# A change to a kernel

A Trainium2 kernel in raw Bass. Each change is traced through the code before it is run; then its result is given, and at the end why.

## The inputs

From the reference program:

~~~python
D_MODEL = 1024
BATCH = 1
SEQ = 512
DEPTH = 1
DEC_BATCH = 8
DEC_SEQ = 8
PAST_LEN = 4096
PAGE_SIZE = 128
H_M = 4
DH_M = D_MODEL // (2 * H_M)
W_M = H_M * DH_M
H_F = 8
DH_F = D_MODEL // (2 * H_F)
W_F = H_F * DH_F
D_MIX = W_M + W_F
N_IN = 4 * W_M + 2 * H_M + 3 * W_F + H_F
D_FF = -(-8 * D_MODEL // (3 * 256)) * 256
CHUNK = 128
Q_BLOCK = 128
FOX_F_BIAS = 4.0
EPS = 1e-6
kernel_name = 'hymba_mlstm_fox_decode_step'
_drawn_inputs = setup_inputs
def setup_inputs(seed: int = 0) -> dict:
    key = jax.random.key(seed)
    ks = jax.random.split(key, 24)
    n_pages = PAST_LEN // PAGE_SIZE
    n_pool = (DEC_BATCH * n_pages * 5) // 4
    nrm = lambda kk, shape, s=1.0: s * jax.random.normal(kk, shape, jnp.float32)
    return {
        'x_prompt': nrm(ks[0], (BATCH, SEQ, D_MODEL)),
        'x_sample': nrm(ks[1], (DEC_BATCH, DEC_SEQ, D_MODEL)),
        'cache_fox_k': nrm(ks[2], (DEPTH, n_pool, PAGE_SIZE, H_F, DH_F)),
        'cache_fox_v': nrm(ks[3], (DEPTH, n_pool, PAGE_SIZE, H_F, DH_F)),
        'cache_fox_logf': jax.nn.log_sigmoid(nrm(ks[4], (DEPTH, n_pool, PAGE_SIZE, H_F)) + FOX_F_BIAS),
        'page_table': jax.random.permutation(ks[5], n_pool)[: DEC_BATCH * n_pages].reshape(DEC_BATCH, n_pages).astype(jnp.int32),
        'state_mlstm_C': nrm(ks[6], (DEPTH, DEC_BATCH, H_M, DH_M, DH_M), 0.5),
        'state_mlstm_n': nrm(ks[7], (DEPTH, DEC_BATCH, H_M, DH_M), 0.5),
        'state_mlstm_m': nrm(ks[8], (DEPTH, DEC_BATCH, H_M)),
        'norm_mix_g': 1.0 + nrm(ks[9], (DEPTH, D_MODEL), 0.01),
        'w_in': nrm(ks[10], (DEPTH, D_MODEL, N_IN), D_MODEL ** -0.5),
        'b_m_igate': nrm(ks[11], (DEPTH, H_M), 0.1),
        'b_m_fgate': jnp.linspace(3.0, 6.0, H_M)[None, :] + nrm(ks[12], (DEPTH, H_M), 0.1),
        'b_f_fgate': FOX_F_BIAS + nrm(ks[13], (DEPTH, H_F), 0.1),
        'mlstm_head_g': 1.0 + nrm(ks[14], (DEPTH, W_M), 0.01),
        'w_out': nrm(ks[15], (DEPTH, D_MIX, D_MODEL), D_MIX ** -0.5),
        'norm_ffn_g': 1.0 + nrm(ks[16], (DEPTH, D_MODEL), 0.01),
        'w_gate': nrm(ks[17], (DEPTH, D_MODEL, D_FF), D_MODEL ** -0.5),
        'w_up': nrm(ks[18], (DEPTH, D_MODEL, D_FF), D_MODEL ** -0.5),
        'w_down': nrm(ks[19], (DEPTH, D_FF, D_MODEL), D_FF ** -0.5),
        'norm_final_g': 1.0 + nrm(ks[20], (D_MODEL,), 0.01),
    }
def setup_inputs(seed=0):
    import zlib
    import numpy as np
    out = dict(_drawn_inputs(seed))
    spreads = {}
    factors = {'cache_fox_logf': 3.644,
     'norm_mix_g': 2.931,
     'mlstm_head_g': 8.0,
     'norm_ffn_g': 8.0,
     'norm_final_g': 5.872}
    for name, (base, spread) in spreads.items():
        noise = np.random.default_rng([zlib.crc32(name.encode()), seed]).standard_normal(out[name].shape)
        drawn = base * np.exp(spread * noise) if base else spread * noise
        out[name] = jnp.asarray(drawn.astype(out[name].dtype))
    for name, factor in factors.items():
        out[name] = (out[name] * factor).astype(out[name].dtype)
    return out
~~~

## The kernel

This version passes the check below. Parts that the changes do not touch are left out, as marked.

~~~python
from contextlib import ExitStack
import numpy as np
import concourse.bass as bass
from concourse import mybir
F32 = mybir.dt.float32
F32R = mybir.dt.float32r
I32 = mybir.dt.int32
ALU = mybir.AluOpType
ACT = mybir.ActivationFunctionType
AX = mybir.AxisListType
P = 128
D = 1024
KT = D // P
SEQ, DB, DS = 512, 8, 8
NS = DB * DS
T = SEQ + NS
TH = T // 2
ST = SEQ // P
HM, DM = 4, 128
HF, DF = 8, 64
NJ = HF // 2
DFF = 2816
FT = DFF // P
PAGES, PAGE = 32, 128
PC = 4
NCH = PAGES // PC
CH = NCH + 1
PAST = PAGES * PAGE
EPS = 1e-6
NEG = -1e30
ROWS_F, ROWS_FF = 32, 64
GR = ROWS_FF + HF
QM, KM, VM, OM, QF, KF, VF = 0, 4, 8, 12, 16, 20, 24
NT_IN = 28
WT = KT * P
WSLOT = 2 * WT
ROUNDS = (12, 10)
U0_OUT = NT_IN
U0_FF = NT_IN + KT
H_AT, X_AT, W_AT = 0, 2 * KT * T, 3 * KT * T
PT_AT = W_AT + 6 * WT
ROWS_AT = PT_AT + NT_IN * T
ACT_AT = W_AT + 6 * WSLOT
STAGE_AT = ACT_AT + 2 * ROUNDS[0] * T
ARENA = STAGE_AT + 2 * T + 448
HALF, OTHER_HALF = range(0, PC // 2), range(PC // 2, PC)
OUT_EARLY = 7
# ... lines 48 to 80 left out
WIDE_COLS = 3 * P + NS + DB + DB * NS + 2 * P + NS
ROW_COLS = HM * P + HF * P + NS + 2 * T
def build(nc, A):
    ctx = ExitStack()
    with ctx:
        def sb(name, shape, dt=F32):
            return ctx.enter_context(nc.sbuf_tensor(name, shape, dt))
        def sem(name):
            return ctx.enter_context(nc.semaphore(name))
        PS = ctx.enter_context(nc.psum_tensor("PS", [P, 8, 512], F32))
# ... lines 91 to 93 left out
        epsc = sb("epsc", [P, 1])
# ... lines 95 to 102 left out
        ones = wide[:, o:o + P]; o += P
# ... lines 104 to 119 left out
        wg = sb("wg", [P, KT, GR])
# ... lines 121 to 145 left out
        def take(words):
            at[0] += words
            assert at[0] <= ARENA, at[0]
            return arena[:, at[0] - words:at[0]]
        def rounded(name, words):
            at[0] += words
            assert at[0] <= ARENA, at[0]
            return nc.alloc_sbuf_tensor_at(name, [P, words], F32R, offset=base + 4 * (at[0] - words))[:, :]
        at[0] = H_AT
        h_hi = rounded("h_hi", KT * T).rearrange("p (k t) -> p k t", k=KT)
        h_lo = rounded("h_lo", KT * T).rearrange("p (k t) -> p k t", k=KT)
# ... lines 157 to 159 left out
        xT = take(KT * T).rearrange("p (k t) -> p k t", k=KT)
        mixT = xT
        at[0] = W_AT
        w_raw_in = [take(WT) for _ in range(2)]
        w_hi_in = [rounded(f"w_hi_in{i}", WT) for i in range(2)]
        w_lo_in = [rounded(f"w_lo_in{i}", WT) for i in range(2)]
        assert at[0] == PT_AT
        PT = take(NT_IN * T).rearrange("p (n t) -> p n t", n=NT_IN)
# ... lines 168 to 174 left out
        sq = take(2 * T).rearrange("p (a t) -> p a t", a=2)
        rb = take(T)
# ... lines 177 to 215 left out
        bias = [take(PAST) for _ in range(2)]
        at[0] = W_AT
        w_raw = [take(WSLOT) for _ in range(2)]
        w_hi = [rounded(f"w_hi{i}", WSLOT) for i in range(2)]
        w_lo = [rounded(f"w_lo{i}", WSLOT) for i in range(2)]
        assert at[0] == ACT_AT
        act_hi = rounded("act_hi", ROUNDS[0] * T).rearrange("p (n t) -> p n t", n=ROUNDS[0])
        act_lo = rounded("act_lo", ROUNDS[0] * T).rearrange("p (n t) -> p n t", n=ROUNDS[0])
        stage = take(2 * T).rearrange("p (a t) -> p a t", a=2)
        bscr = nc.dram_tensor("bias_scratch", [DB, HF, PAST], F32, kind="Internal").ap()
        names = """const_in x_in x_again small_in state_in idx_in lg_in w_in0 w_in1
            k_in0 k_in1 k_in2 k_in3 k_first0 k_first1 k_first2 k_first3
            v_last0 v_last1 v_last2 v_last3 v_in0 v_in1 v_in2 v_in3 bias_in0 bias_in1 bias_out out_dma zeroed
            sq_ready sq_used root_done rinv_done h_ready
# ... lines 230 to 236 left out
            sum_read sum_ready pv_done o_ready ot_done ot_evac
            y_ready y_out passed""".split()
        S = {n: sem(n) for n in names}
        w_in = [S["w_in0"], S["w_in1"]]
        k_in = [S[f"k_in{i}"] for i in range(4)]
        v_in = [S[f"v_in{i}"] for i in range(4)]
        k_first = [S[f"k_first{i}"] for i in range(4)]
        v_last = [S[f"v_last{i}"] for i in range(4)]
        bias_in = [S["bias_in0"], S["bias_in1"]]
        def pair(b):
            return PS[:, b:b + 2, 0:TH]
        def halves(ap):
            return ap.rearrange("p (a t) -> p a t", a=2)
        def stepped(ap, offset, dims):
            return bass.AP(ap.tensor, ap.offset + offset, [ap.ap[0], *dims])
        def hold_here(eng):
            eng.sem_inc(S["passed"], 1)
        def pages(eng, ring, sems, cache, b, c, part=range(PC)):
            hold_here(eng)
            slot = c % 4
            for g in part:
                pg = eng.value_load(ptab[0:1, bass.ds(b * PAGES + c * PC + g, 1)], min_val=0,
                                    max_val=A["npool"] - 1)
                dst = ring[slot][:, g]
                if cache is A["K"]:
                    dst = dst.rearrange("p j k -> p (j k)")
                eng.dma_start(dst, cache[bass.ds(pg, 1), :, :].rearrange("a p n -> p (a n)"))\
                   .then_inc(sems[slot], 16)
        blk = ctx.enter_context(nc.Block())
        @blk.sync
        def _(sp):
            sp.dma_start(xT[:, :, :], A["x"]).then_inc(S["x_in"], 16)
            sp.dma_start(wide[:, :], A["wide"]).then_inc(S["const_in"], 16)
            sp.dma_start(rowc[:, :], A["rows"]).then_inc(S["const_in"], 16)
            sp.dma_start(gains[:, :], A["gains"]).then_inc(S["const_in"], 16)
            sp.dma_start(wg[:, :, :], A["wgate"]).then_inc(S["small_in"], 16)
            sp.dma_start(gbias[:, :], A["gbias"]).then_inc(S["small_in"], 16)
            sp.dma_start(ptab[:, :], A["ptab"]).then_inc(S["small_in"], 16)
            sp.dma_start(mst[:, :], A["m"]).then_inc(S["small_in"], 16)
            sp.dma_start(nst[:, :, :], A["n"]).then_inc(S["small_in"], 16)
            def stream(slots, src, n, words, u0):
                def load(i, s):
                    v = i * 2 + (u0 + s - 1)
                    if not (isinstance(i, int) and v < 1):
                        sp.wait_ge(S["wl_ready"], v)
                    a = src[i * 2 + s] if isinstance(i, int) else \
                        src[bass.ds(i * 2 + s, 1), :, :].rearrange("a p n -> p (a n)")
                    sp.dma_start(slots[s][:, 0:words], a).then_inc(w_in[s], 16)
                for s in range(2):
                    load(0, s)
                with sp.Fori(1, n // 2) as i:
                    for s in range(2):
                        load(i, s)
            stream(w_raw_in, A["win"], NT_IN, WT, 0)
            sp.wait_ge(S["unit_done"], NT_IN)
            sp.dma_start(ctm[:, :, :, :], A["C"]).then_inc(S["state_in"], 16)
            def load_keys(b, c):
                if c >= 4:
                    sp.wait_ge(S["sc_done"], b * CH + c - 3)
                elif not (isinstance(b, int) and b == 0):
                    sp.wait_ge(S["sc_done"], (b - 1) * CH + c + 5)
                pages(sp, kring, k_in, A["K"], b, c, HALF if isinstance(b, int) and b == 0 else range(PC))
            def load_bias(b, par, wait):
                if wait:
                    sp.wait_ge(S["sc_evac"], (b - 1) * CH)
                for h in range(HF):
                    src = bass.AP(bscr.tensor, b * (HF * PAST) + h * PAST, [[0, DS], [1, PAST]])
                    sp.dma_start(bias[par][h * DS:(h + 1) * DS, :], src).then_inc(bias_in[par], 16)
            sp.wait_ge(S["small_in"], 5 * 16)
            sp.wait_ge(S["bias_out"], 8 * 16)
# ... lines 307 to 315 left out
            def batch(b, next_par):
                for c in range(NCH):
                    load_keys(b, c)
                    if c == 3 and next_par is not None:
                        load_bias(b + 1, next_par, True)
# ... lines 321 to 326 left out
            for c in range(NCH):
                sp.wait_ge(S["pv_done"], (DB - 1) * CH + c - 3 if c >= 4 else (DB - 2) * CH + c + 5)
                pages(sp, vring, v_last, A["V"], DB - 1, c, OTHER_HALF)
            sp.wait_ge(S["pv_done"], DB * CH)
            stream(w_raw, A["wout"], KT, WT, U0_OUT)
            sp.wait_ge(S["mixed"], KT)
            sp.dma_start(xT[:, :, :], A["x"]).then_inc(S["x_again"], 16)
            u0 = U0_FF
            for r, n in enumerate(ROUNDS):
                stream(w_raw, A[f"wgu{r}"], n, 2 * WT, u0)
                stream(w_raw, A[f"wdown{r}"], KT, n * P, u0 + n)
                u0 += n + KT
            sp.wait_ge(S["y_ready"], KT)
            sp.dma_start(A["o_y"], y[:, :, :]).then_inc(S["y_out"], 16)
            sp.wait_ge(S["y_out"], 16)
        @blk.gpsimd
        def _(pool):
            nc.gpsimd.memset(epsc[:, :], EPS).then_inc(S["zeroed"], 1)
            nc.gpsimd.memset(ca[:, :], 0.0).then_inc(S["zeroed"], 1)
            nc.gpsimd.memset(qbd[:, :, :, :], 0.0).then_inc(S["zeroed"], 1)
            pool.dma_start(pidx[:, :], A["pidx"]).then_inc(S["idx_in"], 16)
            pool.wait_ge(S["idx_in"], 16)
            pool.wait_ge(S["nh_ready"], KT)
            for half in range(2):
                nc.gpsimd.indirect_dma_start(
                    lg[:, half, :, :].rearrange("p h k -> p (h k)"), None, A["logf"],
                    bass.IndirectOffsetOnAxis(ap=pidx[:, half:half + 1], axis=0)).then_inc(S["lg_in"], 16)
            def split_low(i, s, raw, hi, lo, words, u0):
                u = i * 2 + (u0 + s)
                pool.wait_ge(S["wh_ready"], u + 1)
                nc.gpsimd.tensor_tensor(lo[s][:, 0:words], raw[s][:, 0:words], hi[s][:, 0:words].bitcast(F32),
                                        ALU.subtract).then_inc(S["wl_ready"], 1)
            def split_lows(n, raw, hi, lo, words, u0):
                with pool.Fori(0, n // 2) as i:
                    for s in range(2):
                        split_low(i, s, raw, hi, lo, words, u0)
            split_lows(NT_IN, w_raw_in, w_hi_in, w_lo_in, WT, 0)
            pool.wait_ge(S["page_done"], 1)
            for b in range(DB):
                pool.dma_start(bscr[b].rearrange("h (g k) -> g h k", g=PAGES),
# ... lines 367 to 369 left out
            pool.dma_start(A["o_m"], mout[:, :]).then_inc(S["out_dma"], 16)
            pool.wait_ge(S["tile_evac"], NT_IN)
            pool.dma_start(A["o_kf"], PT[:, KF:KF + NJ, :]).then_inc(S["out_dma"], 16)
            pool.dma_start(A["o_vf"], PT[:, VF:VF + NJ, :]).then_inc(S["out_dma"], 16)
# ... lines 374 to 379 left out
            def queries(b, par):
                if not (isinstance(b, int) and b < 2):
                    pool.wait_ge(S["sc_done"], (b - 1) * CH)
                for p2 in range(2):
                    rows = slice(p2 * DF, p2 * DF + DF)
                    dst = stepped(qbd[rows, par, :, :], p2 * DS, [[NS + 2 * DS, NJ], [1, DS]])
                    nc.gpsimd.tensor_copy(dst, qf_new[rows, :, bass.ds(b * DS, DS)]).then_inc(S["q_ready"], 1)
# ... lines 387 to 396 left out
            def batch(b, par):
                for c in range(NCH):
                    if c >= 4:
                        pool.wait_ge(S["pv_done"], b * CH + c - 3)
                    elif not (isinstance(b, int) and b == 0):
                        pool.wait_ge(S["pv_done"], (b - 1) * CH + c + 5)
                    pages(pool, vring, v_in, A["V"], b, c, HALF if isinstance(b, int) and b == DB - 1 else range(PC))
                    if c == 2 and par is not None:
                        queries(b + 2, par)
# ... lines 406 to 419 left out
        def _(act):
            a = nc.scalar
            def root(n):
                act.wait_ge(S["sq_used"], KT * (n + 1))
                a.activation(halves(rb[:, :]), pair(0), ACT.Sqrt, bias=epsc[:, 0:1], scale=1.0 / D)\
                    .then_inc(S["root_done"], 1)
            act.wait_ge(S["zeroed"], 2)
            root(0)
            def split_high(u, s, raw, hi, words, first=False):
                act.wait_ge(w_in[s], (u - s) * 8 + 16)
                if not first:
                    act.wait_ge(S["unit_done"], u - 1)
                    act.wait_ge(S["wl_ready"], u - 1)
                a.copy(hi[s][:, 0:words], raw[s][:, 0:words]).then_inc(S["wh_ready"], 1)
            def normalised(n):
                for kt in range(KT):
                    act.wait_ge(S["nh_ready"], n * KT + kt + 1)
                    a.copy(h_hi[:, kt, :], sq[:, kt % 2, :]).then_inc(S["nhi_ready"], 1)
            split_high(0, 0, w_raw_in, w_hi_in, WT, True)
            split_high(1, 1, w_raw_in, w_hi_in, WT, True)
# ... lines 440 to 444 left out
            def projected(i, ahead):
                for t in range(4):
                    u = i * 4 + t
                    if t < ahead:
                        split_high(u + 2, t % 2, w_raw_in, w_hi_in, WT)
                    act.wait_ge(S["unit_done"], u + 1)
                    dst = PT[:, bass.ds(u, 1), :].rearrange("p a (g t) -> p (a g) t", g=2)
                    a.copy(dst, pair(2 * t)).then_inc(S["tile_evac"], 1)
# ... lines 453 to 455 left out
            act.wait_ge(S["tile_evac"], NT_IN)
# ... lines 457 to 501 left out
            def fox_biases(h):
                act.wait_ge(S["fb_done"], h + 1)
                if h:
                    act.wait_ge(S["f_max"], ST * h)
                a.copy(ncb, PS[:, 0, :]).then_inc(S["fb_evac"], 1)
# ... lines 507 to 574 left out
            def split_highs(n, words, u0):
                with act.Fori(0, n // 2) as i:
                    for s in range(2):
                        split_high(i * 2 + (u0 + s), s, w_raw, w_hi, words)
# ... lines 579 to 585 left out
                def hidden(i, ahead, u0=u0, f0=f0):
                    for t in range(2):
                        m = i * 2 + t
                        if ahead:
                            split_high(m + (u0 + 2), t, w_raw, w_hi, 2 * WT)
                        act.wait_ge(S["gate_done"], m + (f0 + 1))
                        if not (f0 == 0 and isinstance(i, int) and i == 0):
                            act.wait_ge(S["act_done"], m + (f0 - 1))
                        a.activation(halves(stage[:, t, :]), pair(4 * t), ACT.Silu).then_inc(S["silu_done"], 1)
                        act.wait_ge(S["act_ready"], m + (f0 + 1))
                        a.copy(act_hi[:, bass.ds(m, 1), :].rearrange("p a t -> p (a t)"), stage[:, t, :])\
                            .then_inc(S["act_hi_done"], 1)
# ... lines 598 to 608 left out
        @blk.vector
        def _(dve):
            v = nc.vector
            def norm(n, highs):
                for kt in range(KT):
                    u = n * KT + kt
                    if u >= 2:
                        dve.wait_ge(S["sq_used"], u - 1)
                    v.tensor_tensor(sq[:, kt % 2, :], xT[:, kt, :], xT[:, kt, :], ALU.mult)\
                        .then_inc(S["sq_ready"], 1)
                dve.wait_ge(S["root_done"], n + 1)
                v.reciprocal(rb, rb).then_inc(S["rinv_done"], 1)
                dve.wait_ge(S["rinv_done"], n + 1)
                def scaled(kt, out, done):
                    v.scalar_tensor_tensor(out=out, in0=xT[:, kt, :],
                                           scalar=gains[:, n * KT + kt:n * KT + kt + 1],
                                           in1=rb, op0=ALU.mult, op1=ALU.mult).then_inc(S[done], 1)
                def low_half(kt):
                    dve.wait_ge(S["nhi_ready"], highs + kt + 1)
                    v.tensor_tensor(h_lo[:, kt, :], sq[:, kt % 2, :], h_hi[:, kt, :].bitcast(F32), ALU.subtract)\
                        .then_inc(S["h_ready"], 1)
                if n == 2:
                    for kt in range(KT):
                        scaled(kt, y[:, kt, :], "y_ready")
                    return
                for kt in range(KT):
                    if kt >= 2:
                        low_half(kt - 2)
                        dve.wait_ge(S["h_ready"], n * KT + kt - 1)
                        if n == 0:
                            dve.wait_ge(S["wg_used"], kt - 1)
                    scaled(kt, sq[:, kt % 2, :], "nh_ready")
                low_half(KT - 2)
                low_half(KT - 1)
            dve.wait_ge(S["x_in"], 16)
            dve.wait_ge(S["const_in"], 3 * 16)
            norm(0, 0)
            st = [0]
            def step(ins):
                st[0] += 1
                ins.then_inc(S["gate_step"], 1)
                dve.wait_ge(S["gate_step"], st[0])
            dve.wait_ge(S["small_in"], 5 * 16)
            dve.wait_ge(S["wg_used"], KT)
            v.tensor_scalar(halves(gx), PS[0:GR, 6:8, 0:TH], gbias[:, 0:1], None, ALU.add)\
                .then_inc(S["gate_evac"], 1)
# ... lines 655 to 705 left out
            dve.wait_ge(S["tile_evac"], NT_IN)
# ... lines 707 to 720 left out
            R = ROWS_F + HM
# ... lines 722 to 735 left out
            def mstep(ins):
                mdv[0] += 1
                ins.then_inc(S["mdv"], 1)
                dve.wait_ge(S["mdv"], mdv[0])
            def weigh(h, i):
                n = h * (ST + 1) + i
                rows, w = (P, SEQ - i * P) if i < ST else (NS, NS)
                dve.wait_ge(S["me_ready"], n + 1)
                dve.wait_ge(S["ms_done"], n + 1)
                if n >= 2:
                    dve.wait_ge(S["mnd_done"], n - 1)
                v.tensor_tensor(mstt[0:rows, n % 2, 0:w], PS[0:rows, 4 + n % 2, 0:w], me[0:rows, n % 2, 0:w],
                                ALU.mult).then_inc(S["mst_ready"], 1)
# ... lines 749 to 800 left out
            def fstep(ins):
                fd[0] += 1
                ins.then_inc(S["f_dve"], 1)
                dve.wait_ge(S["f_dve"], fd[0])
# ... lines 805 to 850 left out
            def low_values(b, c):
                for g in (0, 2):
                    dve.wait_ge(S["vh_ready"], b * (2 * NCH) + (2 * c + g // 2 + 2))
                    v.tensor_tensor(v_lo[c % 4][:, g:g + 2, :], vring[c % 4][:, g:g + 2, :],
                                    v_hi[c % 2][:, g:g + 2, :].bitcast(F32), ALU.subtract)\
                        .then_inc(S["vl_ready"], 1)
            def low_probs(b, c):
                rows, g = (P, PC) if c < NCH else (NS, 1)
                dve.wait_ge(S["ph_ready"], b * CH + c + 1)
                v.tensor_tensor(p_t[c % 3][0:rows, 0:g, NS:2 * NS],
                                PS[0:rows, 3 + c % 3, 0:g * NS].rearrange("p (g c) -> p g c", g=g),
                                p_t[c % 3][0:rows, 0:g, 0:NS].bitcast(F32), ALU.subtract)\
                    .then_inc(S["pl_ready"], 1)
# ... lines 864 to 907 left out
            for kt in range(KT):
                dve.wait_ge(S["nhi_ready"], KT + kt + 1)
                v.tensor_tensor(h_lo[:, kt, :], mixT[:, kt, :], h_hi[:, kt, :].bitcast(F32), ALU.subtract)\
                    .then_inc(S["mixed"], 1)
            def residual(per, u0):
                with dve.Fori(0, KT // per) as i:
                    for t in range(per):
                        dve.wait_ge(S["unit_done"], i * per + (u0 + t + 1))
                        dst = xT[:, bass.ds(i * per + t, 1), :].rearrange("p a (g t) -> p (a g) t", g=2)
                        v.tensor_tensor(dst, pair(2 * t), dst, ALU.add).then_inc(S["tile_evac"], 1)
            dve.wait_ge(S["x_again"], 16)
            residual(4, U0_OUT)
            dve.wait_ge(S["tile_evac"], U0_FF)
            norm(1, 2 * KT)
            u0, f0 = U0_FF, 0
            for n in ROUNDS:
                with dve.Fori(0, n // 2) as i:
                    for t in range(2):
                        m = i * 2 + t
                        dve.wait_ge(S["unit_done"], m + (u0 + 1))
                        dve.wait_ge(S["silu_done"], m + (f0 + 1))
                        v.tensor_tensor(halves(stage[:, t, :]), pair(4 * t + 2), halves(stage[:, t, :]), ALU.mult)\
                            .then_inc(S["act_ready"], 1)
                        dve.wait_ge(S["act_hi_done"], m + (f0 + 1))
                        v.tensor_tensor(act_lo[:, bass.ds(m, 1), :].rearrange("p a t -> p (a t)"), stage[:, t, :],
                                        act_hi[:, bass.ds(m, 1), :].rearrange("p a t -> p (a t)").bitcast(F32),
                                        ALU.subtract).then_inc(S["act_done"], 1)
                residual(2, u0 + n)
                u0 += n + KT
                f0 += n
            dve.wait_ge(S["tile_evac"], U0_FF + 2 * KT)
            norm(2, 3 * KT)
        @blk.tensor
        def _(pe):
            mm = nc.tensor.matmul
            def ssq(n):
                for kt in range(KT):
                    pe.wait_ge(S["sq_ready"], n * KT + kt + 1)
                    for g in range(2):
                        last = mm(PS[:, g, 0:TH], ones, sq[:, kt % 2, g * TH:(g + 1) * TH],
                                  start=(kt == 0), stop=(kt == KT - 1))
                    last.then_inc(S["sq_used"], 1)
            def product(bk, hi, lo, x_hi, x_lo, kts):
                for kt in range(kts):
                    for n, (w, x) in enumerate(((hi, x_hi), (hi, x_lo), (lo, x_hi))):
                        for g in range(2):
                            last = mm(PS[:, bk + g, 0:TH], w(kt), x[:, kt, g * TH:(g + 1) * TH],
                                      start=(kt == 0 and n == 0), stop=(kt == kts - 1 and n == 2))
                return last
            def weight_tile(ring, s, n, kts):
                w = ring[s][:, n * kts * P:(n + 1) * kts * P].rearrange("p (k c) -> p k c", k=kts)
                return lambda kt: w[:, kt, :]
            pe.wait_ge(S["const_in"], 3 * 16)
            ssq(0)
            pe.wait_ge(S["small_in"], 5 * 16)
            for kt in range(KT):
                pe.wait_ge(S["nh_ready"], kt + 1)
                for g in range(2):
                    last = mm(PS[0:GR, 6 + g, 0:TH], wg[:, kt, :], sq[:, kt % 2, g * TH:(g + 1) * TH],
                              start=(kt == 0), stop=(kt == KT - 1))
                last.then_inc(S["wg_used"], 1)
            def tiles4(i, hi, lo, u0, first=False):
                for t in range(4):
                    u = i * 4 + (u0 + t)
                    pe.wait_ge(S["wl_ready"], u + 1)
                    if not first:
                        pe.wait_ge(S["tile_evac"], u - 3)
                    elif t == 3:
                        pe.wait_ge(S["gate_evac"], 1)
                    product(2 * t, weight_tile(hi, t % 2, 0, KT), weight_tile(lo, t % 2, 0, KT), h_hi, h_lo, KT)\
                        .then_inc(S["unit_done"], 1)
            pe.wait_ge(S["root_done"], 1)
            pe.wait_ge(S["h_ready"], KT)
            tiles4(0, w_hi_in, w_lo_in, 0, True)
            with pe.Fori(1, NT_IN // 4) as i:
                tiles4(i, w_hi_in, w_lo_in, 0)
            pe.wait_ge(S["tile_evac"], NT_IN)
            pe.wait_ge(S["page_step"], 2)
            mm(PS[:, 5, 0:2 * HF], suffix, pgs[:, :, :].rearrange("p a h -> p (a h)"), start=True, stop=True)\
                .then_inc(S["page_sum"], 1)
            pe.wait_ge(S["qk_scaled"], 2)
            for n in range(3 * (ST + 1)):
# ... lines 990 to 993 left out
                for c in range(4):
                    last = nc.tensor.transpose(PS[0:w, n % 4, c * P:(c + 1) * P], PT[:, t0 + c, i * P:i * P + w],
                                               ident)
                last.then_inc(S["nat_done"], 1)
            R = ROWS_F + HM
            pe.wait_ge(S["rows_act"], 1)
# ... lines 1000 to 1023 left out
                def logits(i):
                    n = h * (ST + 1) + i
                    if i >= 2:
                        pe.wait_ge(S["mst_ready"], n - 1)
                    rows = P if i < ST else NS
                    end = SEQ if i < ST else T
                    mm(PS[0:rows, 4 + n % 2, 0:end - i * P], PT[:, KM + h, i * P:i * P + rows],
                       PT[:, QM + h, i * P:end], start=True, stop=True).then_inc(S["ms_done"], 1)
                def outputs(i):
                    n = h * (ST + 1) + i
                    pe.wait_ge(S["mst_ready"], n + 1)
                    if i < ST:
                        mm(PS[:, 6, i * P:SEQ], vnat[:, i, hc], mstt[:, n % 2, 0:SEQ - i * P],
                           start=(i == 0), stop=(i == ST - 1))
                        mm(PS[:, 7, i * P:SEQ], ones, mstt[:, n % 2, 0:SEQ - i * P],
                           start=(i == 0), stop=(i == ST - 1)).then_inc(S["mnd_done"], 1)
                    else:
                        mm(PS[:, 0, 0:NS], vnat[0:NS, ST, hc], mstt[0:NS, n % 2, 0:NS], start=True, stop=True)
                        mm(PS[:, 1, 0:NS], ones[0:NS, :], mstt[0:NS, n % 2, 0:NS], start=True, stop=True)\
                            .then_inc(S["mnd_done"], 1)
# ... lines 1044 to 1072 left out
            def fox_scores(h):
                rows = slice((h % 2) * DF, (h % 2) * DF + DF)
                if h:
                    pe.wait_ge(S["fb_evac"], h)
                mm(PS[:, 0, :], sel8[:, h * P:(h + 1) * P], ncf[:, 0:SEQ], start=True, stop=True)\
                    .then_inc(S["fb_done"], 1)
                for i in range(ST):
                    if h:
                        pe.wait_ge(S["f_max"], (h - 1) * ST + i + 1)
                    mm(PS[:, 1 + i, 0:(i + 1) * P], PT[rows, QF + h // 2, i * P:(i + 1) * P],
                       PT[rows, KF + h // 2, 0:(i + 1) * P], start=True, stop=True).then_inc(S["fs_done"], 1)
            def fox_outputs(h):
                def turn(j):
                    n = h * ST + j
                    if n >= 2:
                        pe.wait_ge(S["ft_evac"], n - 1)
                    for t in range(j, ST):
                        last = nc.tensor.transpose(PS[:, 5 + j % 2, t * P:(t + 1) * P], pp[:, t, j * P:(j + 1) * P],
                                                   ident)
                    last.then_inc(S["ft_done"], 1)
                def weigh_values(j):
                    pe.wait_ge(S["ft_evac"], h * ST + j + 1)
                    mm(PS[0:DF, 7, j * P:SEQ], fnat[:, j, h * DF:(h + 1) * DF], pts[:, j % 2, j * P:SEQ],
                       start=(j == 0), stop=(j == ST - 1)).then_inc(S["fo_done"], 1)
# ... lines 1097 to 1131 left out
            def turn_probs(b, c):
                pe.wait_ge(S["p_ready"], b * CH + c + 1)
                if not (isinstance(b, int) and b == 0 and c < 3):
                    pe.wait_ge(S["pl_ready"], b * CH + c - 2)
                hold_here(pe)
                for g in range(PC if c < NCH else 1):
                    w = P if c < NCH else NS
                    last = nc.tensor.transpose(PS[0:w, 3 + c % 3, g * NS:(g + 1) * NS],
                                               probs[0:NS, c % 3, g * P:g * P + w], ident[0:NS, 0:NS])
                last.then_inc(S["pt_done"], 1)
# ... lines 1142 to 1155 left out
            def turn_out(b):
                pe.wait_ge(S["o_ready"], b + 1)
                if not (isinstance(b, int) and b == 0):
                    pe.wait_ge(S["ot_evac"], 2 * b)
                for j in range(NJ):
                    last = mm(PS[:, 7, j * NS:(j + 1) * NS], osb[:, j * P:(j + 1) * P], fold, start=True, stop=True)
                last.then_inc(S["ot_done"], 1)
            def sample(b, par, qk, pv, ot):
                for c in range(CH + 2):
                    if qk and c < CH:
                        keys_by_queries(b, par, c)
                    if ot and c == 1:
                        turn_out(b - 2)
                    if pv and 1 <= c <= CH:
                        turn_probs(b - 1, c - 1)
                    if pv and c >= 2:
                        values(b - 1, c - 2)
# ... lines 1173 to 1179 left out
            turn_out(DB - 1)
            pe.wait_ge(S["ot_evac"], 2 * DB)
            pe.wait_ge(S["mixed"], KT)
            with pe.Fori(0, KT // 4) as i:
                tiles4(i, w_hi, w_lo, U0_OUT)
            ssq(1)
            pe.wait_ge(S["h_ready"], 2 * KT)
            u0, f0, down0 = U0_FF, 0, U0_FF
            for n in ROUNDS:
                def hidden(i, u0=u0, f0=f0):
                    for s in range(2):
                        pe.wait_ge(S["wl_ready"], i * 2 + (u0 + s + 1))
                        if f0 or not isinstance(i, int):
                            pe.wait_ge(S["act_ready"], i * 2 + (f0 + s - 1))
                        product(4 * s, weight_tile(w_hi, s, 0, KT), weight_tile(w_lo, s, 0, KT), h_hi, h_lo, KT)\
                            .then_inc(S["gate_done"], 1)
                        product(4 * s + 2, weight_tile(w_hi, s, 1, KT), weight_tile(w_lo, s, 1, KT), h_hi, h_lo, KT)\
                            .then_inc(S["unit_done"], 1)
                pe.wait_ge(S["tile_evac"], down0)
                hidden(0)
                with pe.Fori(1, n // 2) as i:
                    hidden(i)
                f0 += n
                pe.wait_ge(S["act_done"], f0)
                with pe.Fori(0, KT // 2) as i:
                    for s in range(2):
                        pe.wait_ge(S["wl_ready"], i * 2 + (u0 + n + s + 1))
                        pe.wait_ge(S["tile_evac"], i * 2 + (down0 + s - 1))
                        product(2 * s, weight_tile(w_hi, s, 0, n), weight_tile(w_lo, s, 0, n), act_hi, act_lo, n)\
                            .then_inc(S["unit_done"], 1)
                u0 += n + KT
                down0 += KT
            ssq(2)
def kernel(**inputs):
    import concourse.bacc as bacc
    from concourse.bass_utils import run_bass_kernel_spmd
    f = {k: np.asarray(v) for k, v in inputs.items()}
    def tiles(w):
        return w.reshape(w.shape[0] // P, P, w.shape[1]).transpose(1, 0, 2)
    def units(w, width):
        k, n = w.shape
        return w.reshape(k // P, P, n // width, width).transpose(2, 1, 0, 3).reshape(n // width, P, -1)
    w_in = f["w_in"][0]
    g0, f0 = 4 * HM * DM, 4 * HM * DM + 2 * HM
# ... lines 1224 to 1257 left out
    first = 0
# ... lines 1259 to 1268 left out
    A = {k: nc.dram_tensor("in_" + k, a.shape, mybir.dt.from_np(a.dtype), kind="ExternalInput").ap()
         for k, a in arrays.items()}
    for k, s in outs.items():
        A[k] = nc.dram_tensor(k, s, F32, kind="ExternalOutput").ap()
# ... lines 1273 to 1275 left out
    def tokens(a):
        a = a.transpose(2, 1, 0).reshape(T, -1)
        return a[:SEQ], a[SEQ:].reshape(DB, DS, -1)
# ... lines 1279 to 1290 left out
~~~

## The check

Each version is built for the chip and then run in the instruction-level simulator with its race detector on. The run must end, and the outputs must be finite and agree with the reference within bounds. A version can fail by a data race, a semaphore race, a deadlock, NaN or inf, wrong values, a read of memory that it has not written, or a refusal by the build. The simulator fills memory that was never written with NaN and refuses most reads of bytes that still belong to an earlier tile. The race detector takes semaphore waits and drains, with what follows from them, as order. Queue order serves between TensorE's matmuls and transposes, except in the row-tile case below; on another engine it does not order a compute instruction's write after an earlier compute instruction's read, whatever the distance. It also counts as data races, when nothing orders them, two engines on one PSUM bank and 32-partition quadrant, reads included; two matmuls from different row tiles of one tiling mode into one bank and quadrant; and two Pool instructions in which different Q7 cores both read or both write the same 16 partitions, the cores being counted from each operand's start partition. A wait on an engine's compute instruction covers its earlier compute instructions. Most reads of SBUF or PSUM bytes last written under another tensor's name are refused, padding included.

## Change 1, to the kernel above

~~~diff
--- before.py
+++ after.py
@@ -223,7 +223,7 @@
         act_lo = rounded("act_lo", ROUNDS[0] * T).rearrange("p (n t) -> p n t", n=ROUNDS[0])
         stage = take(2 * T).rearrange("p (a t) -> p a t", a=2)
         bscr = nc.dram_tensor("bias_scratch", [DB, HF, PAST], F32, kind="Internal").ap()
-        names = """const_in x_in x_again small_in state_in idx_in lg_in w_in0 w_in1
+        names = """const_in x_in0 x_in1 x_in2 x_in3 x_again small_in state_in idx_in lg_in w_in0 w_in1
             k_in0 k_in1 k_in2 k_in3 k_first0 k_first1 k_first2 k_first3
             v_last0 v_last1 v_last2 v_last3 v_in0 v_in1 v_in2 v_in3 bias_in0 bias_in1 bias_out out_dma zeroed
             sq_ready sq_used root_done rinv_done h_ready
@@ -237,6 +237,7 @@
             sum_read sum_ready pv_done o_ready ot_done ot_evac
             y_ready y_out passed""".split()
         S = {n: sem(n) for n in names}
+        x_in = [S[f"x_in{i}"] for i in range(4)]
         w_in = [S["w_in0"], S["w_in1"]]
         k_in = [S[f"k_in{i}"] for i in range(4)]
         v_in = [S[f"v_in{i}"] for i in range(4)]
@@ -265,7 +266,8 @@
         blk = ctx.enter_context(nc.Block())
         @blk.sync
         def _(sp):
-            sp.dma_start(xT[:, :, :], A["x"]).then_inc(S["x_in"], 16)
+            for i in range(4):
+                sp.dma_start(xT[:, 2 * i:2 * i + 2, :], A["x"][:, 2 * i:2 * i + 2, :]).then_inc(x_in[i], 16)
             sp.dma_start(wide[:, :], A["wide"]).then_inc(S["const_in"], 16)
             sp.dma_start(rowc[:, :], A["rows"]).then_inc(S["const_in"], 16)
             sp.dma_start(gains[:, :], A["gains"]).then_inc(S["const_in"], 16)
@@ -274,7 +276,7 @@
             sp.dma_start(ptab[:, :], A["ptab"]).then_inc(S["small_in"], 16)
             sp.dma_start(mst[:, :], A["m"]).then_inc(S["small_in"], 16)
             sp.dma_start(nst[:, :, :], A["n"]).then_inc(S["small_in"], 16)
-            def stream(slots, src, n, words, u0):
+            def stream(slots, src, n, words, u0, then=lambda: None):
                 def load(i, s):
                     v = i * 2 + (u0 + s - 1)
                     if not (isinstance(i, int) and v < 1):
@@ -284,6 +286,7 @@
                     sp.dma_start(slots[s][:, 0:words], a).then_inc(w_in[s], 16)
                 for s in range(2):
                     load(0, s)
+                then()
                 with sp.Fori(1, n // 2) as i:
                     for s in range(2):
                         load(i, s)
@@ -328,17 +331,19 @@
                 sp.wait_ge(S["pv_done"], (DB - 1) * CH + c - 3 if c >= 4 else (DB - 2) * CH + c + 5)
                 pages(sp, vring, v_last, A["V"], DB - 1, c, OTHER_HALF)
             sp.wait_ge(S["pv_done"], DB * CH)
-            stream(w_raw, A["wout"], KT, WT, U0_OUT)
-            sp.wait_ge(S["mixed"], KT)
-            sp.dma_start(xT[:, :, :], A["x"]).then_inc(S["x_again"], 16)
+            def x_again():
+                sp.wait_ge(S["mixed"], KT)
+                sp.dma_start(xT[:, :, :], A["x"]).then_inc(S["x_again"], 16)
+            stream(w_raw, A["wout"], KT, WT, U0_OUT, x_again)
             u0 = U0_FF
             for r, n in enumerate(ROUNDS):
                 stream(w_raw, A[f"wgu{r}"], n, 2 * WT, u0)
                 stream(w_raw, A[f"wdown{r}"], KT, n * P, u0 + n)
                 u0 += n + KT
-            sp.wait_ge(S["y_ready"], KT)
-            sp.dma_start(A["o_y"], y[:, :, :]).then_inc(S["y_out"], 16)
-            sp.wait_ge(S["y_out"], 16)
+            for kt in range(KT):
+                sp.wait_ge(S["y_ready"], kt + 1)
+                sp.dma_start(A["o_y"][:, kt, :], y[:, kt, :]).then_inc(S["y_out"], 16)
+            sp.wait_ge(S["y_out"], KT * 16)
         @blk.gpsimd
         def _(pool):
             nc.gpsimd.memset(epsc[:, :], EPS).then_inc(S["zeroed"], 1)
@@ -346,21 +351,23 @@
             nc.gpsimd.memset(qbd[:, :, :, :], 0.0).then_inc(S["zeroed"], 1)
             pool.dma_start(pidx[:, :], A["pidx"]).then_inc(S["idx_in"], 16)
             pool.wait_ge(S["idx_in"], 16)
+            def split_low(i, s, raw, hi, lo, words, u0):
+                u = i * 2 + (u0 + s)
+                pool.wait_ge(S["wh_ready"], u + 1)
+                nc.gpsimd.tensor_tensor(lo[s][:, 0:words], raw[s][:, 0:words], hi[s][:, 0:words].bitcast(F32),
+                                        ALU.subtract).then_inc(S["wl_ready"], 1)
+            def split_lows(n, raw, hi, lo, words, u0, first=0):
+                with pool.Fori(first, n // 2) as i:
+                    for s in range(2):
+                        split_low(i, s, raw, hi, lo, words, u0)
+            for s in range(2):
+                split_low(0, s, w_raw_in, w_hi_in, w_lo_in, WT, 0)
             pool.wait_ge(S["nh_ready"], KT)
             for half in range(2):
                 nc.gpsimd.indirect_dma_start(
                     lg[:, half, :, :].rearrange("p h k -> p (h k)"), None, A["logf"],
                     bass.IndirectOffsetOnAxis(ap=pidx[:, half:half + 1], axis=0)).then_inc(S["lg_in"], 16)
-            def split_low(i, s, raw, hi, lo, words, u0):
-                u = i * 2 + (u0 + s)
-                pool.wait_ge(S["wh_ready"], u + 1)
-                nc.gpsimd.tensor_tensor(lo[s][:, 0:words], raw[s][:, 0:words], hi[s][:, 0:words].bitcast(F32),
-                                        ALU.subtract).then_inc(S["wl_ready"], 1)
-            def split_lows(n, raw, hi, lo, words, u0):
-                with pool.Fori(0, n // 2) as i:
-                    for s in range(2):
-                        split_low(i, s, raw, hi, lo, words, u0)
-            split_lows(NT_IN, w_raw_in, w_hi_in, w_lo_in, WT, 0)
+            split_lows(NT_IN, w_raw_in, w_hi_in, w_lo_in, WT, 0, first=1)
             pool.wait_ge(S["page_done"], 1)
             for b in range(DB):
                 pool.dma_start(bscr[b].rearrange("h (g k) -> g h k", g=PAGES),
@@ -421,7 +428,7 @@
             a = nc.scalar
             def root(n):
                 act.wait_ge(S["sq_used"], KT * (n + 1))
-                a.activation(halves(rb[:, :]), pair(0), ACT.Sqrt, bias=epsc[:, 0:1], scale=1.0 / D)\
+                a.activation(halves(rb[:, :]), pair(4), ACT.Sqrt, bias=epsc[:, 0:1], scale=1.0 / D)\
                     .then_inc(S["root_done"], 1)
             act.wait_ge(S["zeroed"], 2)
             root(0)
@@ -609,13 +616,12 @@
         @blk.vector
         def _(dve):
             v = nc.vector
+            def square(kt, u, t):
+                if not (isinstance(u, int) and u < 2):
+                    dve.wait_ge(S["sq_used"], u - 1)
+                x_tile = xT[:, bass.ds(kt, 1), :].rearrange("p a t -> p (a t)")
+                v.tensor_tensor(stage[:, t, :], x_tile, x_tile, ALU.mult).then_inc(S["sq_ready"], 1)
             def norm(n, highs):
-                for kt in range(KT):
-                    u = n * KT + kt
-                    if u >= 2:
-                        dve.wait_ge(S["sq_used"], u - 1)
-                    v.tensor_tensor(sq[:, kt % 2, :], xT[:, kt, :], xT[:, kt, :], ALU.mult)\
-                        .then_inc(S["sq_ready"], 1)
                 dve.wait_ge(S["root_done"], n + 1)
                 v.reciprocal(rb, rb).then_inc(S["rinv_done"], 1)
                 dve.wait_ge(S["rinv_done"], n + 1)
@@ -640,7 +646,10 @@
                     scaled(kt, sq[:, kt % 2, :], "nh_ready")
                 low_half(KT - 2)
                 low_half(KT - 1)
-            dve.wait_ge(S["x_in"], 16)
+            for kt in range(KT):
+                if kt % 2 == 0:
+                    dve.wait_ge(x_in[kt // 2], 16)
+                square(kt, kt, kt % 2)
             dve.wait_ge(S["const_in"], 3 * 16)
             norm(0, 0)
             st = [0]
@@ -909,18 +918,21 @@
                 dve.wait_ge(S["nhi_ready"], KT + kt + 1)
                 v.tensor_tensor(h_lo[:, kt, :], mixT[:, kt, :], h_hi[:, kt, :].bitcast(F32), ALU.subtract)\
                     .then_inc(S["mixed"], 1)
-            def residual(per, u0):
-                with dve.Fori(0, KT // per) as i:
-                    for t in range(per):
-                        dve.wait_ge(S["unit_done"], i * per + (u0 + t + 1))
-                        dst = xT[:, bass.ds(i * per + t, 1), :].rearrange("p a (g t) -> p (a g) t", g=2)
+            def residual(u0, evacuated, squares=None):
+                with dve.Fori(0, KT // 2) as i:
+                    for t in range(2):
+                        dve.wait_ge(S["unit_done"], i * 2 + (u0 + t + 1))
+                        dst = xT[:, bass.ds(i * 2 + t, 1), :].rearrange("p a (g t) -> p (a g) t", g=2)
                         v.tensor_tensor(dst, pair(2 * t), dst, ALU.add).then_inc(S["tile_evac"], 1)
+                        if squares is not None:
+                            dve.wait_ge(S["tile_evac"], i * 2 + (evacuated + t + 1))
+                            square(i * 2 + t, i * 2 + (squares * KT + t), t)
             dve.wait_ge(S["x_again"], 16)
-            residual(4, U0_OUT)
+            residual(U0_OUT, U0_OUT, squares=1)
             dve.wait_ge(S["tile_evac"], U0_FF)
             norm(1, 2 * KT)
             u0, f0 = U0_FF, 0
-            for n in ROUNDS:
+            for r, n in enumerate(ROUNDS):
                 with dve.Fori(0, n // 2) as i:
                     for t in range(2):
                         m = i * 2 + t
@@ -932,7 +944,7 @@
                         v.tensor_tensor(act_lo[:, bass.ds(m, 1), :].rearrange("p a t -> p (a t)"), stage[:, t, :],
                                         act_hi[:, bass.ds(m, 1), :].rearrange("p a t -> p (a t)").bitcast(F32),
                                         ALU.subtract).then_inc(S["act_done"], 1)
-                residual(2, u0 + n)
+                residual(u0 + n, U0_FF + r * KT, squares=2 if n == ROUNDS[-1] else None)
                 u0 += n + KT
                 f0 += n
             dve.wait_ge(S["tile_evac"], U0_FF + 2 * KT)
@@ -940,47 +952,58 @@
         @blk.tensor
         def _(pe):
             mm = nc.tensor.matmul
-            def ssq(n):
-                for kt in range(KT):
-                    pe.wait_ge(S["sq_ready"], n * KT + kt + 1)
+            def ssq(n, kt, t):
+                pe.wait_ge(S["sq_ready"], kt + (n * KT + 1))
+                for g in range(2):
+                    last = mm(PS[:, 4 + g, 0:TH], ones, stage[:, t, g * TH:(g + 1) * TH],
+                              start=(isinstance(kt, int) and kt == 0), stop=(isinstance(kt, int) and kt == KT - 1))
+                last.then_inc(S["sq_used"], 1)
+            def product_step(bk, hi, lo, x_hi, x_lo, kt, kts):
+                for n, (w, x) in enumerate(((hi, x_hi), (hi, x_lo), (lo, x_hi))):
                     for g in range(2):
-                        last = mm(PS[:, g, 0:TH], ones, sq[:, kt % 2, g * TH:(g + 1) * TH],
-                                  start=(kt == 0), stop=(kt == KT - 1))
-                    last.then_inc(S["sq_used"], 1)
+                        last = mm(PS[:, bk + g, 0:TH], w(kt), x[:, kt, g * TH:(g + 1) * TH],
+                                  start=(kt == 0 and n == 0), stop=(kt == kts - 1 and n == 2))
+                return last
             def product(bk, hi, lo, x_hi, x_lo, kts):
                 for kt in range(kts):
-                    for n, (w, x) in enumerate(((hi, x_hi), (hi, x_lo), (lo, x_hi))):
-                        for g in range(2):
-                            last = mm(PS[:, bk + g, 0:TH], w(kt), x[:, kt, g * TH:(g + 1) * TH],
-                                      start=(kt == 0 and n == 0), stop=(kt == kts - 1 and n == 2))
+                    last = product_step(bk, hi, lo, x_hi, x_lo, kt, kts)
                 return last
             def weight_tile(ring, s, n, kts):
                 w = ring[s][:, n * kts * P:(n + 1) * kts * P].rearrange("p (k c) -> p k c", k=kts)
                 return lambda kt: w[:, kt, :]
             pe.wait_ge(S["const_in"], 3 * 16)
-            ssq(0)
+            for kt in range(KT):
+                ssq(0, kt, kt % 2)
             pe.wait_ge(S["small_in"], 5 * 16)
-            for kt in range(KT):
-                pe.wait_ge(S["nh_ready"], kt + 1)
-                for g in range(2):
-                    last = mm(PS[0:GR, 6 + g, 0:TH], wg[:, kt, :], sq[:, kt % 2, g * TH:(g + 1) * TH],
-                              start=(kt == 0), stop=(kt == KT - 1))
-                last.then_inc(S["wg_used"], 1)
-            def tiles4(i, hi, lo, u0, first=False):
-                for t in range(4):
-                    u = i * 4 + (u0 + t)
+            for kt in range(KT + 2):
+                if kt < KT:
+                    pe.wait_ge(S["nh_ready"], kt + 1)
+                    for g in range(2):
+                        last = mm(PS[0:GR, 6 + g, 0:TH], wg[:, kt, :], sq[:, kt % 2, g * TH:(g + 1) * TH],
+                                  start=(kt == 0), stop=(kt == KT - 1))
+                    last.then_inc(S["wg_used"], 1)
+                if kt >= 2:
+                    if kt == 2:
+                        pe.wait_ge(S["wl_ready"], 2)
+                    pe.wait_ge(S["h_ready"], kt - 1)
+                    for t in range(2):
+                        last = product_step(2 * t, weight_tile(w_hi_in, t, 0, KT), weight_tile(w_lo_in, t, 0, KT),
+                                            h_hi, h_lo, kt - 2, KT)
+                        if kt - 2 == KT - 1:
+                            last.then_inc(S["unit_done"], 1)
+            def projected(i, first=False):
+                for t in range(2 if first else 0, 4):
+                    u = i * 4 + t
                     pe.wait_ge(S["wl_ready"], u + 1)
                     if not first:
                         pe.wait_ge(S["tile_evac"], u - 3)
                     elif t == 3:
                         pe.wait_ge(S["gate_evac"], 1)
-                    product(2 * t, weight_tile(hi, t % 2, 0, KT), weight_tile(lo, t % 2, 0, KT), h_hi, h_lo, KT)\
-                        .then_inc(S["unit_done"], 1)
-            pe.wait_ge(S["root_done"], 1)
-            pe.wait_ge(S["h_ready"], KT)
-            tiles4(0, w_hi_in, w_lo_in, 0, True)
+                    product(2 * t, weight_tile(w_hi_in, t % 2, 0, KT), weight_tile(w_lo_in, t % 2, 0, KT),
+                            h_hi, h_lo, KT).then_inc(S["unit_done"], 1)
+            projected(0, True)
             with pe.Fori(1, NT_IN // 4) as i:
-                tiles4(i, w_hi_in, w_lo_in, 0)
+                projected(i)
             pe.wait_ge(S["tile_evac"], NT_IN)
             pe.wait_ge(S["page_step"], 2)
             mm(PS[:, 5, 0:2 * HF], suffix, pgs[:, :, :].rearrange("p a h -> p (a h)"), start=True, stop=True)\
@@ -1180,36 +1203,46 @@
             turn_out(DB - 1)
             pe.wait_ge(S["ot_evac"], 2 * DB)
             pe.wait_ge(S["mixed"], KT)
-            with pe.Fori(0, KT // 4) as i:
-                tiles4(i, w_hi, w_lo, U0_OUT)
-            ssq(1)
-            pe.wait_ge(S["h_ready"], 2 * KT)
+            def model_tiles(u0, evacuated, x_hi, x_lo, kts, squares=None):
+                def two(i):
+                    for s in range(2):
+                        pe.wait_ge(S["wl_ready"], i * 2 + (u0 + s + 1))
+                        pe.wait_ge(S["tile_evac"], i * 2 + (evacuated + s - 1))
+                        product(2 * s, weight_tile(w_hi, s, 0, kts), weight_tile(w_lo, s, 0, kts), x_hi, x_lo, kts)\
+                            .then_inc(S["unit_done"], 1)
+                        if squares is not None and not (isinstance(i, int) and s == 0):
+                            ssq(squares, i * 2 + (s - 1), 1 - s)
+                two(0)
+                with pe.Fori(1, KT // 2) as i:
+                    two(i)
+                if squares is not None:
+                    ssq(squares, KT - 1, 1)
+            model_tiles(U0_OUT, U0_OUT, h_hi, h_lo, KT, squares=1)
             u0, f0, down0 = U0_FF, 0, U0_FF
             for n in ROUNDS:
                 def hidden(i, u0=u0, f0=f0):
                     for s in range(2):
+                        first = f0 == 0 and isinstance(i, int)
                         pe.wait_ge(S["wl_ready"], i * 2 + (u0 + s + 1))
-                        if f0 or not isinstance(i, int):
+                        if not first:
                             pe.wait_ge(S["act_ready"], i * 2 + (f0 + s - 1))
-                        product(4 * s, weight_tile(w_hi, s, 0, KT), weight_tile(w_lo, s, 0, KT), h_hi, h_lo, KT)\
-                            .then_inc(S["gate_done"], 1)
-                        product(4 * s + 2, weight_tile(w_hi, s, 1, KT), weight_tile(w_lo, s, 1, KT), h_hi, h_lo, KT)\
-                            .then_inc(S["unit_done"], 1)
+                        for kt in range(KT):
+                            if first and s == 0:
+                                pe.wait_ge(S["h_ready"], KT + kt + 1)
+                            for t in range(2):
+                                last = product_step(4 * s + 2 * t, weight_tile(w_hi, s, t, KT),
+                                                    weight_tile(w_lo, s, t, KT), h_hi, h_lo, kt, KT)
+                                if kt == KT - 1:
+                                    last.then_inc(S[("gate_done", "unit_done")[t]], 1)
                 pe.wait_ge(S["tile_evac"], down0)
                 hidden(0)
                 with pe.Fori(1, n // 2) as i:
                     hidden(i)
                 f0 += n
                 pe.wait_ge(S["act_done"], f0)
-                with pe.Fori(0, KT // 2) as i:
-                    for s in range(2):
-                        pe.wait_ge(S["wl_ready"], i * 2 + (u0 + n + s + 1))
-                        pe.wait_ge(S["tile_evac"], i * 2 + (down0 + s - 1))
-                        product(2 * s, weight_tile(w_hi, s, 0, n), weight_tile(w_lo, s, 0, n), act_hi, act_lo, n)\
-                            .then_inc(S["unit_done"], 1)
+                model_tiles(u0 + n, down0, act_hi, act_lo, n, squares=2 if n == ROUNDS[-1] else None)
                 u0 += n + KT
                 down0 += KT
-            ssq(2)
 def kernel(**inputs):
     import concourse.bacc as bacc
     from concourse.bass_utils import run_bass_kernel_spmd
~~~

### Trace

1. Hunks in order.
 - Semaphores: `x_in` becomes `x_in0..3`, with a list `x_in`.
 - SP: x loads as four two-tile DMAs. `stream` gains `then`. The second x load moves between the first two `wout` loads and the loop. `o_y` leaves in eight DMAs.
 - Pool: units 0 and 1 of `split_low` move ahead of the `nh_ready` wait and the gather; the loop starts at 1.
 - ACT: `root` reads `pair(4)` instead of `pair(0)`.
 - DVE: squares leave `norm`, go to `stage` instead of `sq`, and for norms 1 and 2 run inside `residual`, now two tiles per trip.
 - PE: `ssq` uses banks 4 and 5 one tile at a time; `product_step`; units 0 and 1 interleaved with the `wg` matmuls; `tiles4` replaced by `projected` and `model_tiles`; `hidden` interleaves gate and up and waits on `h_ready` per kt.

2. x load. Each `x_in[i]` gets one DMA and is waited at 16, the full count that the Trainium skill's DMA page demands. DVE waits `x_in[kt // 2]` at kt 0, 2, 4, 6; tiles 2i and 2i+1 are exactly that slice. No printed line still uses `S["x_in"]`. For `o_y`, eight DMAs share `y_out`, but the only wait is for the total of 128, so no partial count is trusted. `wait_ge(S["y_ready"], kt + 1)` precedes each read, and later writes go to other kt.

3. Squares, norm 0. u=0,1 have no wait; u=2 waits `sq_used` 1, whose matmul read slot 0; u=7 waits 6, slot 1 read by kt=5. PE waits `sq_ready` kt+1, and the start flag is on kt 0 only. `root(0)` waits 8. Does `stage` clash with `sq` or `rb` if they share arena bytes? STAGE_AT = 39936; the offset of `sq` is left out. Even on overlap, `rb` is written after `sq_used` 8 and `sq` after `root_done`, so every `stage` read is finished. All three are slices of `arena`, so the name is the same. Whether another early buffer, such as `ca`, lies in words 39936 to 41087 stands in omitted lines.

4. `sq` in norm 0 now has `scaled` as first writer. For kt 0 and 1 there is no earlier reader. For kt=2: `low_half(0)` waits `nhi_ready` 1, then `h_ready` 1 and `wg_used` 1 are waited, so ACT, DVE and PE readers of slot 0 are all done.

5. Does the interleaved PE start deadlock? kt=0,1: `nh_ready` 1, 2, then `wg_used` 1, 2. kt=2: `nh_ready` 3 needs DVE `low_half(0)` and `wg_used` 1: available. Then PE waits `wl_ready` 2: Pool needs `wh_ready` 2 from ACT, whose two first splits stand right after `root(0)` and need only the first weight DMAs, which have no wait (v = -1 and 0). Then `h_ready` 1 is already met. kt=7: `nh_ready` 8 needs `wg_used` 6, given at PE kt=5, whose own step needed `h_ready` 4, made before `scaled(5)`. kt=8 and 9 need `h_ready` 7 and 8, the two trailing `low_half` calls. It runs through.

6. The removed `pe.wait_ge(S["root_done"], 1)`: unit 2 writes banks 4 and 5, which `root(0)` read. PE has waited `h_ready` 8, and DVE made it after waiting `root_done` 1. Covered. Unit 3 in banks 6 and 7 still waits `gate_evac`. Units 0 and 1 use banks 0 to 3 with their own start at kt 0, n 0, while `wg` accumulates in 6 and 7; by the Trainium skill's PSUM page start clears only its own bank, so the open groups do not disturb each other. `unit_done` reaches 1 and 2 in order at the last kt. ACT copies bank 0 after `unit_done` 1 while PE is in bank 2 or later; `projected(1)` waits `tile_evac` 1 before bank 0.

7. Pool order. `split_low(0, 0..1)` makes `wl_ready` 1 and 2, the Fori from 1 makes 3 to 28; other calls keep `first=0`. SP reloads raw slot 0 after `wl_ready` 1, which follows both readers. The gather keeps its `nh_ready` wait and is only issued later; nothing printed before `nh_ready` 8 needs `lg_in`.

8. `x_again` earlier. Does SP block weights that `mixed` needs? `mixed` comes from DVE after `nhi_ready`. The first two `wout` loads are already issued. Unit 30 cannot be split before `unit_done` 29, and PE begins only after `mixed` 8, in the passing kernel too; so the copies behind `mixed` cannot lie behind unit 30. No cycle. The bytes of mixT are free once `mixed` is 8: DVE read them and had waited for ACT's copies.

9. `model_tiles(U0_OUT, ...)`, counts. two(0): s=0 waits `wl_ready` 29, `tile_evac` 27, banks 0-1; s=1 waits 30 and 28, banks 2-3, then `ssq(1, 0, 0)` waits `sq_ready` 9 with start. i=1, s=0: `tile_evac` 29, `ssq` kt=1, slot 1, `sq_ready` 10; s=1: kt=2, slot 0. i=3: kt 5 and 6; the tail does kt 7 with stop. Order 0 to 7, slots kt%2, no start inside the loop; nothing else writes banks 4 and 5, so the bits persist.

10. DVE side: tile 0 waits `unit_done` 29, adds, makes `tile_evac` 29, waits 28+0+1 = 29, then squares with u=8 waiting `sq_used` 7. i=1, t=0: u=10 waits 9, the count after PE read slot 0's tile 0. i=3, t=1: u=15 waits 14. PE's product m+2 waits tile m's evacuation only, and `ssq(m)` follows product m+1, so the chain advances. The wait on `tile_evac` orders the add before the square's read, which the Vector page says same-engine order alone would not.

11. Bank 4 and 5 users before `ssq(1)`: `turn_probs` put results in 3 + c%3, read by ACT and by DVE's `low_probs`. `low_probs` waits `ph_ready` and precedes `mixed` on DVE, and PE waits `mixed` 8. Closed. Earlier readers of `stage`'s bytes in the sample phase are partly in omitted lines; those on DVE or feeding `mixed` are covered by the `unit_done` chain.

12. `hidden`. Banks 4-7 for s=1 need `root(1)` finished: the first trip waits `h_ready` 9 to 16, all after `root_done` 2. h_hi and h_lo overwriting: `norm(1)` follows `sq_used` 16, which follows all output products. `gate_done` on t=0 and `unit_done` on t=1 at kt 7 keep the counts. Next pair: i=1, s=0 waits `act_ready` 1, so banks 0-3 were read by ACT and DVE. ACT's Silu into `stage` waits `gate_done` 1, after every `ssq(1)` read. Buffers reused by act_hi and act_lo are also behind `h_ready` 16, because `gate_done` needs the kt=7 step.

13. Round 2, squares=2, f0=24... correction: f0 after both rounds is 22, since ROUNDS is 12 and 10. PE waits `act_done` 22, so banks 0-7 are read. DVE's first square overwrites `stage` slot 0, last read by DVE's own subtraction and ACT's copy. Queue order does not serve, but `unit_done` at the first down tile follows PE's `act_done` wait, so it does. evacuated = 36 + 8 = 44; first wait 45 matches 28+8+8+1. u=16 waits `sq_used` 15, slot 0's last use. `root(2)` at 24 follows all act reads on PE, so an `rb` inside the act area is safe.

14. Operands: square has two SBUF inputs at partition 0; `ssq` is fp32 by fp32 into 288 columns, under one bank. Three semaphores are added; the total is in omitted names.

15. Forecast: every printed chain closes. The riskiest new access is the square written to `stage`; `dve.wait_ge(S["sq_used"], u - 1)` and the `unit_done` wait close it. What remains open is an unseen early occupant of those bytes. A pass is expected.

Verdict before the run: it passes the check (chance of passing: 84 in 100).

### Result

The version passed the check.

## Why change 1 passed

A near version deadlocked:

~~~text
DeadlockException: Deadlock detected!
simulate(): machine quiescent with 14 timeline(s) still parked — deadlock:
  Core 0: PL waits for DVE, DVE waits for PE, PE waits for PL.
  The program has branches, so an instruction said to be still to come may never run.
  Core 0: PL is stuck at I-3655 (RegisterMove, just before kernel.py:354): nh_ready (Sem156) is 5 and must be >= 8. DVE I-8170 (TensorScalarPtr, kernel.py:625) would add 1, but DVE is stuck at it; 10 more instructions would add to it.
  Core 0: DVE is stuck at I-
~~~

From that version to this one (the hunks that bear on the fault; 3 others are left out):

~~~diff
--- before.py
+++ after.py
@@ -350,4 +352,15 @@
             pool.dma_start(pidx[:, :], A["pidx"]).then_inc(S["idx_in"], 16)
             pool.wait_ge(S["idx_in"], 16)
+            def split_low(i, s, raw, hi, lo, words, u0):
+                u = i * 2 + (u0 + s)
+                pool.wait_ge(S["wh_ready"], u + 1)
+                nc.gpsimd.tensor_tensor(lo[s][:, 0:words], raw[s][:, 0:words], hi[s][:, 0:words].bitcast(F32),
+                                        ALU.subtract).then_inc(S["wl_ready"], 1)
+            def split_lows(n, raw, hi, lo, words, u0, first=0):
+                with pool.Fori(first, n // 2) as i:
+                    for s in range(2):
+                        split_low(i, s, raw, hi, lo, words, u0)
+            for s in range(2):
+                split_low(0, s, w_raw_in, w_hi_in, w_lo_in, WT, 0)
             pool.wait_ge(S["nh_ready"], KT)
             for half in range(2):
@@ -355,14 +368,5 @@
                     lg[:, half, :, :].rearrange("p h k -> p (h k)"), None, A["logf"],
                     bass.IndirectOffsetOnAxis(ap=pidx[:, half:half + 1], axis=0)).then_inc(S["lg_in"], 16)
-            def split_low(i, s, raw, hi, lo, words, u0):
-                u = i * 2 + (u0 + s)
-                pool.wait_ge(S["wh_ready"], u + 1)
-                nc.gpsimd.tensor_tensor(lo[s][:, 0:words], raw[s][:, 0:words], hi[s][:, 0:words].bitcast(F32),
-                                        ALU.subtract).then_inc(S["wl_ready"], 1)
-            def split_lows(n, raw, hi, lo, words, u0):
-                with pool.Fori(0, n // 2) as i:
-                    for s in range(2):
-                        split_low(i, s, raw, hi, lo, words, u0)
-            split_lows(NT_IN, w_raw_in, w_hi_in, w_lo_in, WT, 0)
+            split_lows(NT_IN, w_raw_in, w_hi_in, w_lo_in, WT, 0, first=1)
             pool.wait_ge(S["page_done"], 1)
             for b in range(DB):
~~~

The easiest break was the new PE start. At its `kt == 2` step PE now runs `pe.wait_ge(S["wl_ready"], 2)` before issuing the `wg` matmul for tile 3. Those two increments come from Pool's `split_low`. This version places `split_low(0, s, w_raw_in, w_hi_in, w_lo_in, WT, 0)` before `pool.wait_ge(S["nh_ready"], KT)`, so they need only `wh_ready`, which ACT raises from its first two splits after `root(0)`.

In the near version `split_low` stood after that Pool wait. The message shows the ring: Pool holds at `nh_ready` 5, needing 8; DVE waits for PE; PE waits for Pool. The count fits: PE gives `wg_used` 3 at `kt == 2`, then parks on `wl_ready`. DVE's `scaled(kt)` waits `wg_used` for `kt - 1`, so tiles 0 to 4 are made (5) and tile 5 needs `wg_used` 4. The message names I-8170, which would add to `nh_ready`, as the instruction DVE is stuck at. The semaphore it lacks is cut off, but "DVE waits for PE" fits only the `wg_used` wait there, since `h_ready` is raised by DVE itself.

The deciding rule is from the code: each engine issues its waits in program order, so an increment placed behind a wait cannot feed that wait. Three other hunks also differ and are not printed, but the ring in the message closes without them.

On a chip. No chip run of this version is shown, and a pass in the simulator leaves that open.

The trace in hindsight. Step 5 decided it: it asked whether the interleaved PE start deadlocks and traced `wl_ready` 2 through Pool to ACT's first splits. Step 7 gave the Pool order that makes this true. One false step: step 13 first says "f0=24", corrected there to 22, yet ends with "`root(2)` at 24"; `root(2)` waits `sq_used` for `KT * (n + 1)`, which is 24, so only the first is wrong. Steps 3, 11 and 14 leaned on left-out lines: early occupants of the `stage` bytes, earlier readers in the sample phase and the semaphore total. The pass settles these for the simulator's check.

To carry over. When a consumer's wait is moved earlier into an interleaved loop, follow the producer's queue back and check that no wait ahead of the producing instruction needs a later step of that same loop.
